# A change to a kernel

A Trainium2 kernel in Tile. Each change is traced through the code before it is run; then its result is given, and at the end why.

## The inputs

From the reference program:

~~~python
D_MODEL = 1024
BATCH = 1
SEQ = 1024
DEPTH = 2
CTX_LEN = 256
GRID_W = 64
HEAD_DIM = 64
DN_HEADS = 4
GA_HEADS = 4
GA_KV_HEADS = 2
WA_HEADS = 4
WA_KV_HEADS = 2
FT_GROUPS = 4
FT_GROUP_DIM = 64
D_MIX = (DN_HEADS + GA_HEADS + WA_HEADS) * HEAD_DIM + FT_GROUPS * FT_GROUP_DIM
DN_DIM = DN_HEADS * HEAD_DIM
DN_COLS = 4 * DN_DIM + 4 * DN_HEADS
GA_COLS = (GA_HEADS + 2 * GA_KV_HEADS) * HEAD_DIM
WA_COLS = (WA_HEADS + 2 * WA_KV_HEADS) * HEAD_DIM
FT_COLS = FT_GROUPS * FT_GROUP_DIM
IN_COLS = DN_COLS + GA_COLS + WA_COLS + FT_COLS
CONV_W = 3
DN_CHUNK = 64
Q_BLOCK = 128
WINDOW = 128
ROPE_THETA = 10000.0
FFN_HIDDEN = 256 * math.ceil(8 * D_MODEL / (3 * 256))
N_MOD = 6
EPS = 1e-6
NEG_INF = -1e30
kernel_name = 'hybrid_dit_deltanet_gqa_window_fourier'
_drawn_inputs = setup_inputs
def setup_inputs(seed: int = 0) -> dict:
    key = jax.random.key(seed)
    ks = jax.random.split(key, 22)
    f32 = jnp.float32
    def normal(k, shape, scale):
        return jax.random.normal(k, shape, f32) * scale
    def gain(k, shape):
        return 1.0 + 0.02 * jax.random.normal(k, shape, f32)
    dt = jnp.exp(jax.random.uniform(ks[11], (DEPTH, 2, DN_HEADS), f32, math.log(1e-3), math.log(1e-1)))
    return {
        'x': normal(ks[0], (BATCH, SEQ, D_MODEL), 1.0),
        'c': normal(ks[1], (BATCH, D_MODEL), 1.0),
        'ctx': normal(ks[2], (BATCH, CTX_LEN, D_MODEL), 1.0),
        'c_ctx': normal(ks[3], (D_MODEL,), 1.0),
        'norm1_g': gain(ks[4], (DEPTH, D_MODEL)),
        'norm2_g': gain(ks[5], (DEPTH, D_MODEL)),
        'w_ada': normal(ks[6], (DEPTH, D_MODEL, N_MOD * D_MODEL), 0.5 * D_MODEL ** -0.5),
        'b_ada': normal(ks[7], (DEPTH, N_MOD * D_MODEL), 0.01),
        'w_in': normal(ks[8], (DEPTH, D_MODEL, IN_COLS), D_MODEL ** -0.5),
        'dn_conv_w': normal(ks[9], (DEPTH, CONV_W, 3 * DN_DIM), CONV_W ** -0.5),
        'dn_A_log': jnp.log(jax.random.uniform(ks[10], (DEPTH, 2, DN_HEADS), f32, 1.0, 16.0)),
        'dn_dt_bias': dt + jnp.log(-jnp.expm1(-dt)),
        'dn_norm_g': gain(ks[12], (DEPTH, HEAD_DIM)),
        'ga_q_norm': gain(ks[13], (DEPTH, HEAD_DIM)),
        'ga_k_norm': gain(ks[14], (DEPTH, HEAD_DIM)),
        'wa_q_norm': gain(ks[15], (DEPTH, HEAD_DIM)),
        'wa_k_norm': gain(ks[16], (DEPTH, HEAD_DIM)),
        'wa_sink': normal(ks[17], (DEPTH, WA_HEADS), 0.5),
        'w_out': normal(ks[18], (DEPTH, D_MIX, D_MODEL), D_MIX ** -0.5),
        'w_ffn_gate': normal(ks[19], (DEPTH, D_MODEL, FFN_HIDDEN), D_MODEL ** -0.5),
        'w_ffn_up': normal(ks[20], (DEPTH, D_MODEL, FFN_HIDDEN), D_MODEL ** -0.5),
        'w_ffn_down': normal(ks[21], (DEPTH, FFN_HIDDEN, D_MODEL), FFN_HIDDEN ** -0.5),
    }
def setup_inputs(seed=0):
    import zlib
    import numpy as np
    out = dict(_drawn_inputs(seed))
    spreads = {}
    factors = {'ctx': 3.663,
     'norm1_g': 8.0,
     'norm2_g': 6.386,
     'b_ada': 3.875,
     'dn_norm_g': 8.0,
     'ga_q_norm': 8.0,
     'ga_k_norm': 8.0,
     'wa_q_norm': 8.0,
     'wa_k_norm': 8.0,
     'wa_sink': 8.0}
    for name, (base, spread) in spreads.items():
        noise = np.random.default_rng([zlib.crc32(name.encode()), seed]).standard_normal(out[name].shape)
        drawn = base * np.exp(spread * noise) if base else spread * noise
        out[name] = jnp.asarray(drawn.astype(out[name].dtype))
    for name, factor in factors.items():
        out[name] = (out[name] * factor).astype(out[name].dtype)
    return out
~~~

## The kernel

This version passes the check below. Parts that the changes do not touch are left out, as marked.

~~~python
import math
from contextlib import ExitStack
from itertools import chain, cycle
import numpy as np
import concourse.bass as bass
import concourse.tile as tile
from concourse import mybir
F32 = mybir.dt.float32
F32R = mybir.dt.float32r
BF16 = mybir.dt.bfloat16
AF = mybir.ActivationFunctionType
ALU = mybir.AluOpType
AX = mybir.AxisListType
PSUM = bass.MemoryType.PSUM
DRAM = bass.MemoryType.DRAM
D = 1024
SEQ = 1024
CTX = 256
L = 2
HID = 2816
NHID = HID // 128
EPS = 1e-6
NB = (512, 512, 256)
CT = 2
PN1, PN2, PBA, PCV, PDG, PDT, PAL, PSK, NPAR = 0, 8, 16, 64, 82, 83, 91, 99, 103
# ... lines 26 to 32 stand in the diff
        self.tc, self.nc, self.ins, self.out = tc, tc.nc, ins, out
        self.dbg = dbg or {}
        nc = tc.nc
        self.V, self.A, self.G, self.T, self.S = nc.vector, nc.scalar, nc.gpsimd, nc.tensor, nc.sync
        self.pool = ctx.enter_context(tc.tile_pool(name="sb", bufs=1))
        self.pp = ctx.enter_context(tc.tile_pool(name="ps", bufs=1, space=PSUM))
        self.dp = ctx.enter_context(tc.tile_pool(name="dr", bufs=1, space=DRAM))
        self.n = 0
        self.bufs = dict(CFG)
        self.group = None
        self.table, self.marker, self.since = None, None, []
    def nm(self, s):
        self.n += 1
        return f"{s}_{self.n}"
# ... lines 47 to 49 left out
    def t(self, tag, shape, dt=F32, bufs=None):
        return self.pool.tile(shape, dt, name=self.nm(tag), tag=tag, bufs=bufs or self.bufs.get(tag, 2))
    def u8(self, dt=F32, name="u8"):
        return self.t("u8", [128, 2048], dt)
    def s2(self, dt=F32):
        return self.t("s2", [128, 512], dt)
    def u4(self, dt=F32):
        return self.t("u4", [128, 1024], dt)
    def z4(self, dt=F32):
        return self.t("z4", [128, 1024], dt)
    def k1(self, dt=F32):
        return self.t("k1", [128, 256], dt)
    def w(self, dt=F32):
        return self.t("w", [128, 1088], dt)
# ... lines 64 to 66 left out
    def ps(self):
        return self.pp.tile([128, 512], F32, name=self.nm("b1"), tag="b1", bufs=4)
    def d1(self):
        return self.pp.tile([128, 512], F32, name=self.nm("d1"), tag="d1", bufs=2)
    def d2(self):
        return self.pp.tile([128, 2, 512], F32, name=self.nm("d2"), tag="d2", bufs=1)
# ... lines 73 to 76 left out
    def act(self, out, in_, f, **kw):
        s = TABLES.get(f)
        if s is None:
            return self.A.activation(out, in_, f, **kw)
        if s != self.table:
            m = self.A.preload_act_table_set(s)
            for o in self.since:
                self.after(m, o)
            self.table, self.marker, self.since = s, m, []
        i = self.A.activation(out, in_, f, **kw)
        self.after(i, self.marker)
        self.since.append(i)
        return i
    def after(self, i, o):
        self.tc.add_manual_dep(i.ins, o.ins.name, mybir.DependencyInfo(
            mybir.DependencyClass.NoSync, mybir.DependencyReason.DATA), reason="table set")
    def inorder(self, group):
        if self.group:
            self.after(group[0], self.group[-1])
        self.group = group
    def tt(self, out, a, b, op, eng=None):
        return (eng or self.V).tensor_tensor(out=out, in0=a, in1=b, op=op)
    def stt(self, out, a, s, b, o0, o1):
        return self.V.scalar_tensor_tensor(out=out, in0=a, scalar=s, in1=b, op0=o0, op1=o1)
    def mm(self, out, l, r, start=True, stop=True):
        return self.T.matmul(out, l, r, start=start, stop=stop)
    def split(self, src, hi, lo, lo_eng=None):
        self.A.copy(hi, src)
        self.tt(lo, src, hi.bitcast(F32), ALU.subtract, lo_eng)
    def wload(self, src, n, lo_eng=None):
        raw, hi, lo = self.w(), self.w(F32R), self.w(F32R)
        self.last = self.S.dma_start(out=raw[:, :n], in_=src)
        self.split(raw[:, :n], hi[:, :n], lo[:, :n], lo_eng or self.G)
        return hi, lo
    def consts(self):
        i = self.ins
        self.cst = self.one([128, NCST])
        self.S.dma_start(out=self.cst[:, :CRP], in_=i["cst"][:, :CRP])
        self.bcst = self.one([128, NBCST], BF16)
        self.S.dma_start(out=self.bcst, in_=i["bcst"])
# ... lines 117 to 119 left out
        self.blk = c[:, CBK:CBK + 128]
# ... lines 121 to 144 left out
        self.S.dma_start(out=cc, in_=i["cc"])
        self.cs = self.one([128, 8, 32])
# ... lines 147 to 149 left out
        for r in range(2):
            self.S.dma_start(out=self.cd[r].rearrange("(k p) -> p k", p=128), in_=self.cs[:, :, r])
# ... lines 152 to 155 left out
        for l in range(L):
# ... lines 157 to 159 left out
            self.nea.append(n)
        self.sk8, self.nsk8 = [], []
        for l in range(L):
            n = self.one([128, 4])
            self.V.tensor_scalar(out=n, in0=self.par[l][:, PSK:PSK + 4], scalar1=8.0, scalar2=None, op0=ALU.mult)
            self.sk8.append(n)
            n = self.one([128, 4])
            self.V.tensor_scalar(out=n, in0=self.sk8[-1], scalar1=-1.0, scalar2=None, op0=ALU.mult)
            self.nsk8.append(n)
        self.mod = [self.one([128, 2, 6, 8]) for _ in range(L)]
        self.mod2 = self.one([128, 2, 6, 8])
        self.am = [self.one([128, 2, 2, 8]) for _ in range(L)]
    def ada(self, l, md):
        ps = self.ps()
        src = self.ins["wada"][l]
        for k in range(8):
            raw = self.w()
            self.last = self.S.dma_start(out=raw[:, :1024], in_=src[k * 128:(k + 1) * 128, md * 1024:(md + 1) * 1024])
            for g in range(4):
                self.mm(ps[32 * g:32 * g + 32, :256], self.cs[:, k, :], raw[:, g * 256:(g + 1) * 256], k == 0, k == 7)
            yield
        m4 = self.k1()
        self.A.copy(m4, ps[:, :256])
# ... lines 183 to 191 left out
        yield
    def scales(self, l, md):
        if md in (1, 4):
            w = 0 if md == 1 else 1
            pn = self.par[l][:, (PN1, PN2)[w]:(PN1, PN2)[w] + 8]
            for r in range(2):
                self.stt(self.am[l][:, r, w, :], self.mod[l][:, r, md, :], 1.0, pn, ALU.add, ALU.mult)
    def ada_v(self, l, mds, raws):
        dump = self.t("k1", [128, 512], BF16)
        cb = [s.rearrange("p a b c -> p (a b c)") for s in self.st]
        for kh in range(2):
            for r in range(2):
                d = self.S.dma_start(out=cb[r], in_=self.cd[r:r + 1, kh * 512:kh * 512 + 512].broadcast_to([128, 512]))
                self.after(d, self.last)
            acc = (self.mod[l], self.mod2)[kh]
            for md in mds:
                for j in range(4):
                    raw = raws()
                    d = self.S.dma_start(out=raw, in_=self.ins["wadt"][l, md, kh, j])
                    self.after(d, self.last)
                    for m in range(2):
                        x = raw[:, 512 * m:512 * m + 512]
                        for r in range(2):
                            self.V.scalar_tensor_tensor(out=x if r else dump[:, :512], in0=x, scalar=1.0, in1=cb[r], op0=ALU.mult, op1=ALU.mult,
                                                        accum_out=acc[:, r, md, 2 * j + m:2 * j + m + 1])
                    yield
                if kh:
                    ba = self.par[l][:, PBA + md * 8:PBA + md * 8 + 8].unsqueeze(1).broadcast_to([128, 2, 8])
                    mod = self.mod[l][:, :, md, :]
                    self.tt(mod, mod, self.mod2[:, :, md, :], ALU.add)
                    self.tt(mod, mod, ba, ALU.add)
                    self.scales(l, md)
    def act_tiles(self, blk, dt=F32, tags=None):
        n = NB[blk]
# ... lines 226 to 233 stand in the diff
            if after:
                self.after(d, after)
        return x
    def norm(self, x, blk, l, which, h, late=False):
        n, r = NB[blk], int(blk == CT)
        ps = None
        for k in range(8):
            sq = self.s2()[:, :n]
            self.act(sq, x[k], AF.Square)
            if k if late else k % 2:
                self.tt(ss, ss, sq, ALU.add, self.V if which else self.G)
            else:
                ss = sq
            if k == 7 or (not late and k % 2):
                if ps is None:
                    ps = self.d1()[:, :n]
                self.mm(ps, self.ones, ss, late or k == 1, k == 7)
            yield
        sh = self.mod[l][:, r, 3 * which, :]
        am = self.am[l][:, r, which, :]
        rs = self.s2()[:, :n]
        self.act(rs, ps, AF.Ln, scale=1.0 / D, bias=self.eps)
        self.act(rs, rs, AF.Exp, scale=-0.5)
        if which and blk != CT:
            yield from self.operands_norm(x, blk, am, sh, rs, h)
            return
        th = tl = None
        if blk == 1:
            th, tl = {0: "y4", 1: "y4", 2: "y4"}, {0: "o4", 1: "o4"}
        hi = self.act_tiles(blk, F32R, th)[0]
        if which:
            t = self.u8(F32R).rearrange("p (k n) -> p k n", n=n)
            lo = [t[:, k] for k in range(8)]
        else:
            lo = self.act_tiles(blk, F32R, tl)[0]
        h[blk] = hi, lo
        for k in range(8):
            t = self.s2()[:, :n]
            self.stt(t, x[k], am[:, k:k + 1], rs, ALU.mult, ALU.mult)
            self.act(hi[k], t, AF.Identity, bias=sh[:, k:k + 1])
            self.stt(lo[k], t, sh[:, k:k + 1], hi[k].bitcast(F32), ALU.add, ALU.subtract)
# ... lines 275 to 298 stand in the diff
        ks = list(ks)
        out = []
        for j, k in enumerate(ks):
            a, b = first and j == 0, last and j == len(ks) - 1
            out.append(self.mm(ps, wh(k), xh(k), a, False))
            out.append(self.mm(ps, wh(k), xl(k), False, False))
            out.append(self.mm(ps, wl(k), xh(k), False, b))
        return out
    def wk(self, w, cols=128):
        return tuple((lambda k, v=t[:, :8 * cols].rearrange("p (k c) -> p k c", c=cols): v[:, k, :]) for t in w)
    def part(self, src, tile, eng=None):
        n = math.prod(src.shape[1:])
        hl = tile[:, :n], tile[:, n:2 * n]
        self.split(src, *((t.rearrange("p (c f) -> p c f", f=src.shape[2]) if len(src.shape) == 3 else t) for t in hl), eng)
        return hl
    def left(self, a, ct=False):
        (a11, a12), (a21, a22) = a
        n = math.prod(a11.shape[1:])
        eng = iter(LOS * 2)
        def add(x, y, op):
            t = self.s2()[:, :n]
            if len(x.shape) == 3:
                t = t.rearrange("p (c f) -> p c f", f=x.shape[2])
            self.tt(t, x, y, op, self.G)
# ... lines 323 to 405 stand in the diff
            for u in range(2):
                raws = [self.w()[:, :1024] for _ in range(2)]
                for e, raw in enumerate(raws):
# ... lines 409 to 415 stand in the diff
                        self.act(s, c, AF.Silu)
                    else:
                        self.tt(s, s, c, ALU.mult, self.G if j else self.V)
                for e, s in enumerate(sc):
                    if u == 0:
                        self.act(s, two[:, e, :256], AF.Silu)
                    else:
                        self.tt(s, s, two[:, e, :256], ALU.mult)
                        self.S.dma_start(out=hdc[p, :, 256 * e:256 * e + 256], in_=s)
                if 2 * p + u > 0:
                    for _ in range(3):
                        next(side, None)
            self.S.dma_start(out=hd[p], in_=sg)
# ... lines 429 to 473 stand in the diff
        for b in blks:
            ps = self.ps()[:, :NB[b]]
            self.fm(ps, w, (lambda k: h[b][0][k], lambda k: h[b][1][k]))
            evict(b, ps)
    def proj_tm(self, l, g, blks, h, evict, ab=(), bg=None):
        cols = 272 if g == 0 else 256
        src = self.ins["wt0"][l] if g == 0 else self.ins["wt"][l, g - 1]
        ws = [self.wload(src[kh], 4 * cols, self.V if CT in blks and kh else self.G) for kh in range(2)]
        ws = [[t[:, :4 * cols].rearrange("p (k c) -> p k c", c=cols) for t in w] for w in ws]
        for b in blks:
            n = 16 if b in ab else cols
            for j in range(NB[b] // 128):
                ps = self.ps()[:, :n]
                sl = slice(j * 128, (j + 1) * 128)
                for k in range(8):
                    wh, wl = ws[k // 4][0][:, k % 4, :n], ws[k // 4][1][:, k % 4, :n]
                    xh, xl = h[b][0][k][:, sl], h[b][1][k][:, sl]
                    self.mm(ps, xh, wh, k == 0, False)
                    self.mm(ps, xh, wl, False, False)
                    self.mm(ps, xl, wh, False, k == 7)
# ... lines 494 to 496 left out
    def dn_new(self, lat, l, with_o):
        s = Seq()
        s.lat, s.l, s.with_o = lat, l, with_o
        s.T, s.blks = (8, (0, 1)) if lat else (2, (CT,))
        s.ab = self.t("ab", [128, 8, 16])
        if lat:
            kq = {(a, b): self.u4().rearrange("p (j n) -> p j n", j=2) for b in range(2) for a in range(2)}
            vt = {b: self.u4().rearrange("p (a n) -> p a n", a=2) for b in range(2)}
            s.kqb = lambda a, b: kq[a, b]
            s.vtb = lambda a, b: vt[b][:, a, :]
        else:
            kq = self.u4().rearrange("p (a j n) -> p a j n", a=2, j=2)
            vv = self.u4()
            vt = vv[:, :512].rearrange("p (a n) -> p a n", a=2)
            s.o4 = [vv[:, 512:].rearrange("p (t c) -> p t c", c=256)]
            S = self.u4().rearrange("p (d s i) -> p d s i", d=2, i=64)
# ... lines 513 to 516 left out
        s.dr = [self.dram([128, 2, 768]) for _ in range(s.T)]
# ... lines 518 to 520 left out
    def blocks(self):
        for d in range(2):
            for q in range(4):
                yield d, q, slice(32 * q, 32 * q + 32), slice(32 * (q % 2), 32 * (q % 2) + 32)
    def dn_conv(self, s, m, b, ps):
        n, a = NB[b], m % 2
        dst = s.vtb(a, b) if m < 2 else s.kqb(a, b)[:, 1 if m < 4 else 0, :]
        w = self.par[s.l][:, PCV + 3 * m:PCV + 3 * m + 3]
        self.act(dst, ps, AF.Copy, scale=w[:, 1:2])
        self.stt(dst[:, 1:n], ps[:, 0:n - 1], w[:, 0:1], dst[:, 1:n], ALU.mult, ALU.add)
        self.stt(dst[:, 0:n - 1], ps[:, 1:n], w[:, 2:3], dst[:, 0:n - 1], ALU.mult, ALU.add)
        if b == 0:
            e = self.t("edge", [128, 1], bufs=4)
            self.V.tensor_copy(e, ps[:, n - 1:n])
            s.edge[m] = (e, dst)
            return
        if b == 1:
            e, d0 = s.edge.pop(m)
            self.stt(dst[:, 0:1], e, w[:, 0:1], dst[:, 0:1], ALU.mult, ALU.add)
            self.stt(d0[:, 511:512], ps[:, 0:1], w[:, 2:3], d0[:, 511:512], ALU.mult, ALU.add)
            self.act(d0, d0, AF.Silu)
        self.act(dst, dst, AF.Silu)
    def dn_l2(self, s, a, j, b):
        n = NB[b]
        x = s.kqb(a, b)[:, j, :]
        z = self.z4()
        sq, rs = z[:, :n], z[:, 512:512 + n]
        self.tt(sq, x, x, ALU.mult, self.G)
        ps = self.d1()[:, :n]
        self.mm(ps, self.blk, sq)
        self.act(rs, ps, AF.Ln, bias=self.eps)
        self.act(rs, rs, AF.Exp, scale=-0.5, bias=self.ln8 if j == 1 else 0.0)
        self.tt(x, x, rs, ALU.mult)
    def dn_gates(self, s):
        T, par = s.T, self.par[s.l]
# ... lines 556 to 561 left out
        self.V.tensor_scalar(out=u[:, :, 8:16], in0=ab[:, :, 8:16], scalar1=-1.0, scalar2=None, op0=ALU.mult)
# ... lines 563 to 567 left out
        G = sm("g_g")
        self.tt(G, u[:, :, 0:8], bc(self.nea[s.l]), ALU.mult)
        ps = self.d1()
# ... lines 571 to 573 left out
        s.G, s.BC, s.KD = G, sm("g_bc"), sm("g_kd")
# ... lines 575 to 578 left out
        for d in range(2):
            hs = slice(4 * d, 4 * d + 4)
# ... lines 581 to 588 left out
        for c in range(2):
            ph = self.d1()[:, :T * 8]
            hc = slice(64 * c, 64 * c + 64)
# ... lines 592 to 603 left out
        ps = self.d1()
# ... lines 605 to 610 left out
    def dn_gram(self, s, t, dc):
# ... lines 612 to 614 left out
        for c in range(2):
            cs = slice(64 * c, 64 * c + 64)
# ... lines 617 to 622 left out
        for a in range(2):
            cs = slice(256 + a * 128, 384 + a * 128)
# ... lines 625 to 639 left out
        self.S.dma_start(out=s.dr[t][:, :, 0:n], in_=ki[:, :, 0:n])
        self.S.dma_start(out=s.dr[t][:, :, 512:], in_=v.unsqueeze(1).broadcast_to([128, 2, 256]))
    def dn_solve(self, s):
        ns = 4 * s.T
        V = self.V
# ... lines 645 to 652 left out
        for j in range(1, 31):
            n = 31 - j
            for d in range(2):
                z, eng = zs[d].rearrange("p (r i) -> p r i", i=32), (V, V if s.lat else self.G)[d]
# ... lines 657 to 706 left out
    def dn_scan(self, s):
# ... lines 708 to 710 left out
        T, nj = s.T, 2 if s.with_o else 1
        if s.lat:
            s.o4 = [self.t("o4", [128, 1024]).rearrange("p (t c) -> p t c", c=256) for _ in range(2)]
        slot = lambda j: s.o4[j // 4][:, j % 4, :]
        half = [slice(0, 64), slice(64, 128)]
        for i in range(2 * T):
# ... lines 717 to 719 left out
            for d in range(2):
                R = half[ch[d] % 2]
                src = s.dr[ch[d] // 2][R, d, :]
# ... lines 723 to 742 left out
            for h in range(4):
                hs = slice(64 * h, 64 * h + 64)
                for d in range(2):
                    R = half[ch[d] % 2]
# ... lines 747 to 750 left out
            for a in range(2):
                for d in range(2):
                    R, cs = half[ch[d] % 2], slice(128 * a, 128 * a + 128)
# ... lines 754 to 767 left out
            if s.with_o:
                for h in range(4):
                    hs = slice(64 * h, 64 * h + 64)
                    for d in range(2):
                        R = half[ch[d] % 2]
# ... lines 773 to 784 left out
    def dn_out(self, s, zd, y):
        par, T, n = self.par[s.l], s.T, min(4, s.T)
        for G, o4 in enumerate(s.o4):
# ... lines 788 to 802 left out
            for a in range(2):
                q = p[:, a, :128 * n].rearrange("p (u q i) -> p u q i", q=4, i=64)
                for k in range(2):
# ... lines 806 to 808 left out
                    for v in range(2):
                        src = q[:, :, (0, 3)[v] if k == 0 else 1 + v, :]
# ... lines 811 to 822 left out
        self.V.tensor_scalar(out=v, in0=ms, scalar1=scale, scalar2=EPS, op0=ALU.mult, op1=ALU.add)
# ... lines 824 to 827 left out
        self.V.tensor_scalar(out=v, in0=v, scalar1=-0.5, scalar2=1.5, op0=ALU.mult, op1=ALU.add)
        self.tt(ms, y, v, ALU.mult)
    def qk_norm(self, l, ps, nh, gi, t, xn, sw, out):
# ... lines 831 to 834 left out
        self.V.tensor_reduce(out=ms, in_=h3(sw), axis=AX.X, op=ALU.add)
# ... lines 836 to 845 left out
        x4, s4 = (ap.rearrange("p (h s f) -> p h s f", s=2, f=32) for ap in (xn, sw))
        h2 = lambda ap: ap.rearrange("p (h f) -> p h f", f=32)
# ... lines 848 to 869 left out
    def kv_load(self, l, g, K):
        for b in (CT, 0, 1):
# ... lines 872 to 898 left out
            for j in range(0, nt, 2):
# ... lines 900 to 906 left out
                src = vr[:, j:j + 2].rearrange("p t (h i) -> p t h i", h=2)
# ... lines 908 to 917 left out
        ps = self.d1() if g else self.ps()
# ... lines 919 to 930 left out
    def scores(self, l, g, K, q1, q2, loc, t):
        mx = self.t("mx", [128, 4, 4])
        for h in range(4):
# ... lines 934 to 941 left out
            else:
# ... lines 943 to 945 left out
                two = self.d1().rearrange("p (e n) -> p e n", e=2)
# ... lines 947 to 949 left out
                if loc:
                    two = self.d2()
# ... lines 952 to 975 left out
        ps = (self.d1() if g else self.ps())[0:64, :128]
# ... lines 977 to 980 left out
    def attend(self, l, g, b, j, K, sc, y):
# ... lines 982 to 984 left out
        for i in range(0, len(keys), 2):
            for kv in range(2):
# ... lines 987 to 1000 left out
                P, hl = self.s2(), (self.w if g else self.u4)(F32R)
                hi, lo = hl[:, :w], hl[:, 512:512 + w]
# ... lines 1003 to 1009 left out
                for a, (kb, kt) in enumerate(kk):
                    v = K[kb][2][kt][:, kv]
                    cs = slice(256 * a, 256 * a + 256)
# ... lines 1013 to 1045 left out
    def u_load(self, l, b):
        n = NB[b] // 128
        raw, hi, lo = (x[:, :256 * n].rearrange("p (t c) -> p t c", c=256)
                       for x in (self.u4(), self.u4(F32R), self.u4(F32R)))
        self.S.dma_start(out=raw, in_=self.ud[l, b])
# ... lines 1051 to 1057 left out
    def fourier(self, l, y):
# ... lines 1059 to 1070 left out
        for e in range(2):
            pz = [self.ps() for _ in range(2)]
            uh = lambda z, t, c: ul[e][z][:, t, c * 128:(c + 1) * 128]
            for k2 in range(2):
                hi, lo = (t[:, :1024].rearrange("p (t n) -> p t n", t=2) for t in
# ... lines 1076 to 1102 left out
    def fourier_ctx(self, y):
        hi, lo = (t[:, :512].rearrange("p (t n) -> p t n", t=2) for t in self.wload(self.ins["tabc"], 512))
# ... lines 1105 to 1127 left out
    def layer(self, l, H, pre=iter(()), side=iter(())):
# ... lines 1129 to 1131 left out
        self.S.dma_start(out=self.gn, in_=i["gn"][l])
# ... lines 1133 to 1160 left out
        for m in range(8):
            if wc or m not in (2, 3, 6, 7):
                self.proj_fm(l, m, (CT,), H, z_evict(m) if m > 5 else lambda b, ps: self.dn_conv(sc, m, b, ps))
                next(pre, None)
                next(pre, None)
        for g, ev in tm:
            if wc or g in (0, 1, 3):
                self.proj_tm(l, g, (CT,), H, ev, () if wc else (0,), bg=lambda: [next(pre, None) for _ in range(2)])
        for _ in pre:
            pass
        gc = chain(self.dn_prep(sc), self.dn_solve(sc))
        for _ in range(7 if wc else 5):
            next(gc)
        sl = self.dn_new(True, l, True)
        for m in range(8):
            self.proj_fm(l, m, (0, 1), H, z_evict(m) if m > 5 else lambda b, ps: self.dn_conv(sl, m, b, ps))
            for _ in range(2):
                next(gc, None)
            for _ in range(3):
                next(side, None)
        for _ in gc:
            pass
        self.ab.update({0: sl.ab[:, 0:4], 1: sl.ab[:, 4:8]})
        l2 = self.dn_l2s(sl)
        self.proj_tm(l, 0, (0, 1), H, qev[0], bg=lambda: [next(l2, None), next(side, None)])
        for _ in side:
            pass
# ... lines 1188 to 1190 left out
        step = lambda: next(dn, None)
        for g, ev in tm[1:]:
            self.proj_tm(l, g, (0, 1), H, ev, bg=step)
        ch = self.s2()[:, :256]
        self.S.dma_start(out=ch, in_=i["chan"])
        ct = self.s2(F32R).rearrange("p (u z c) -> p u z c", u=2, z=2)
        self.chn = [ct[:, u] for u in range(2)]
        self.split(ch.rearrange("p (z c) -> p z c", z=2), self.chn[0], self.chn[1], self.V)
        if wc:
            self.fourier_ctx(y)
        for _ in self.fourier(l, y):
            step()
        for _ in self.kv_load(l, 0, K[0]):
            step()
        blks = (CT, 0, 1) if wc else (0, 1)
        xn, h2, norms = {}, {}, {}
        gate = self.mod[l][:, :, 2, :]
        def parts(b):
            yh, yl = {}, {}
            for g in (1, 2, 3, 0):
# ... lines 1211 to 1214 left out
                tag = "y4" if b == 1 and g in ((1, 2) if wc else ()) else "u4"
                hi = self.t(tag, [128, 1024], F32R)
                if b == 0 and wc:
                    if g in (1, 3):
                        low = self.u8(F32R)
                    lo = low[:, 1024:] if g in (2, 0) else low[:, :1024]
                elif b == 1 and g:
                    lo = self.t("u4" if g == 3 else "o4", [128, 1024], F32R)
                else:
                    lo = self.u8(F32R)[:, :1024] if b == 1 else self.u4(F32R)
                self.split(f, *(t.rearrange(form, k=2, n=NB[b]) for t in (hi, lo)), self.V if g in (1, 2) else self.G)
                hi, lo = (t.rearrange("p (g k n) -> p g k n", k=2, n=NB[b]) for t in (hi, lo))
                for e in range(hi.shape[1]):
                    for k in range(2):
                        yh[2 * (g // 2 * 2 + e if b == CT else g) + k] = hi[:, e, k]
                        yl[2 * (g // 2 * 2 + e if b == CT else g) + k] = lo[:, e, k]
            return (lambda k: yh[k]), (lambda k: yl[k])
        xd = {"xT": self.dp.tile([2, 4, 128, 1024], F32, name=self.nm("xd"), tag=self.nm("xd")),
              "ctxT": self.dp.tile([2, 128, 1024], F32, name=self.nm("xd"), tag=self.nm("xd"))}
# ... lines 1234 to 1247 stand in the diff
                    self.stt(xn[b][m], ps, gate[:, int(b == CT), m:m + 1], xn[b][m], ALU.mult, ALU.add)
                    if b == CT:
                        d = xd["ctxT"][m // 4].rearrange("p (k n) -> p k n", k=4)[:, m % 4]
                    else:
                        d = xd["xT"][b, m // 2].rearrange("p (k n) -> p k n", k=2)[:, m % 2]
                    self.S.dma_start(out=d, in_=xn[b][m])
                if m:
                    for b in group:
                        next(norms[b])
                for _ in range(2 * len(prev) + (m == 0)):
                    next(beside, None)
        tiles = [(g, b, j) for g in range(2) for b in blks for j in range(NB[b] // 128)]
        nt = len(tiles) // 2
        queue = [self.queries(l, *tiles[0])]
        kvl = self.kv_load(l, 1, K[1])
        for n in range(len(tiles) + 1):
            if n == nt:
                for c in range(2):
                    hi = self.nmr[0][:, 4:8]
                    for nm in self.nmr:
                        if c == 0:
                            self.A.copy(nm[:, 4:8], self.sk8[l])
                        else:
                            self.tt(nm[:, 8:12], self.sk8[l], hi.bitcast(F32), ALU.subtract)
            if n == nt - 3:
                next(kvl)
                next(kvl)
            if n == nt - 1:
                for _ in chain(dn, kvl):
                    pass
            gens = []
            if n < len(tiles) - 1:
                queue.append(self.queries(l, *tiles[n + 1]))
            if n < len(tiles):
                gens.append(self.scores(l, tiles[n][0], K[tiles[n][0]], *queue[n]))
            if n > 0:
                g, b, j = tiles[n - 1]
                gens.append(self.attend(l, g, b, j, K[g], queue[n - 1], y))
            c = 0
            while gens:
                gens = [x for x in gens if next(x, self) is not self]
                c += 1
                if c % 3 == 0:
                    step()
                    if n >= nt:
                        next(dno, None)
        for _ in dno:
            pass
        project(blks[:-1], ())
        project(blks[-1:], blks[:-1])
        for _ in norms[blks[-1]]:
            pass
        nxt = {}
        norms.clear()
        def last(b, m, x):
            if l == L - 1:
# ... lines 1304 to 1313 stand in the diff
        return nxt, chain(*norms.values())
    def dn_l2s(self, s):
        for b in s.blks:
            for a in range(2):
                for j in range(2 if s.with_o else 1):
                    self.dn_l2(s, a, j, b)
                    yield
    def dn_prep(self, s, l2=True):
        if l2:
            yield from self.dn_l2s(s)
        if s.lat:
            s.S = [self.u8().rearrange("p (s i) -> p s i", i=64) for _ in range(2)]
        self.dn_gates(s)
        yield
        dc = self.dn_decay(s, 0)
        for t in range(s.T):
            nxt = self.dn_decay(s, t + 1) if t + 1 < s.T else None
            self.dn_gram(s, t, dc)
            dc = nxt
# ... lines 1333 to 1336 left out
            yield
    def run(self):
        self.consts()
        self.qd, self.kvd, self.ud = {}, {}, {}
        z = {0: "z4", 1: "z4"}
        x = {CT: self.xload(CT, self.ins, z)}
        for md in (1, 0):
            for _ in self.ada(0, md):
                pass
        xs = {"xT": self.dp.tile([2, 4, 128, 1024], F32, name="xs", tag="xs")}
        self.xsrc = [self.ins, xs]
        H = {}
        for _ in self.norm(x[CT], CT, 0, 0, H):
            pass
        def rest():
            for b in (0, 1):
                yield from self.norm(self.xload(b, self.ins, {} if b else {**z, 2: "o4", 3: "o4"}, self.last), b, 0, 0, H)
        H, rest = self.layer(0, H, rest(),
                       self.ada_v(0, range(2, 6), lambda: self.t("u8", [128, 2048])[:, :1024]))
        self.layer(1, H, rest)
def both(*gens):
    gens = list(gens)
    while gens:
        for g in list(gens):
            try:
                yield next(g)
            except StopIteration:
                gens.remove(g)
def alt(*engs):
    it = cycle(engs)
    return lambda: next(it)
class Seq:
    pass
def _consts():
    import ml_dtypes
    p = np.arange(128)
    same = (p[:, None] // 64) == (p[None, :] // 64)
# ... lines 1374 to 1385 left out
    b[:, BDN:BDN + 128] = np.where(np.stack([f, r], 1), 0.0, -1e30).reshape(128, 128)
# ... lines 1387 to 1392 left out
    rope = np.stack([cos, -sin, sin], 1).reshape(8, 128, 3, 32).transpose(1, 0, 2, 3).reshape(128, 768)
# ... lines 1394 to 1402 left out
    tabl = tabl.reshape(2, 2, 2, 128, 512).transpose(0, 1, 3, 2, 4).reshape(2, 2, 128, 1024)
    c, s = table(CTX)
    tabc = np.concatenate([c, s], -1).reshape(2, 128, 256).transpose(1, 0, 2).reshape(128, 512)
    a = 2 * np.pi * ((q[:, None] * q[None, :]) % 64) / 64
    chan = np.zeros((128, 2, 128))
    for z, m in enumerate((np.cos(a), np.sin(a))):
        for h in range(2):
            chan[64 * h:64 * h + 64, z, 64 * h:64 * h + 64] = m / 256.0
    return {"cst": cst, "bcst": b.astype(ml_dtypes.bfloat16), "tabl": tabl.astype(np.float32),
            "tabc": tabc.astype(np.float32), "chan": chan.reshape(128, 256).astype(np.float32)}
def _layout(i):
    i = {k: np.asarray(v) for k, v in i.items()}
    o = {}
    o["xT"] = i["x"][0].T.reshape(4, 2, 128, 2, 512).transpose(3, 0, 2, 1, 4).reshape(2, 4, 128, 1024)
    o["ctxT"] = i["ctx"][0].T.reshape(2, 4, 128, 256).transpose(0, 2, 1, 3).reshape(2, 128, 1024)
    o["cc"] = np.stack([i["c"][0], i["c_ctx"]], -1).reshape(8, 128, 2).transpose(1, 0, 2).reshape(128, 16)
    o["wada"] = i["w_ada"]
    o["wadt"] = i["w_ada"].reshape(L, 2, 512, 6, 4, 2, 128).transpose(0, 3, 1, 4, 6, 5, 2).reshape(L, 6, 2, 4, 128, 1024)
    w = i["w_in"]
    def fm(w, n):
        return w.reshape(L, 8, 128, n, 128).transpose(0, 3, 2, 1, 4).reshape(L, n, 128, 1024)
    def tm(w):
        c = w.shape[-1]
        return w.reshape(L, 2, 4, 128, c).transpose(0, 1, 3, 2, 4).reshape(L, 2, 128, 4 * c)
    o["wdn"] = fm(np.concatenate([w[:, :, 512:768], w[:, :, 0:256], w[:, :, 256:512], w[:, :, 768:1024]], -1), 8)
    o["wt0"] = tm(w[:, :, 1024:1296])
# ... lines 1429 to 1436 stand in the diff
    cv = np.concatenate([cv[:, :, 512:768], cv[:, :, 0:256], cv[:, :, 256:512]], -1)
    cv = cv.reshape(L, 3, 6, 128).transpose(0, 3, 2, 1).reshape(L, 128, 18)
    dg = np.concatenate([i["dn_norm_g"]] * 2, -1).reshape(L, 128, 1)
    o["par"] = np.concatenate(
        [col(i["norm1_g"]), col(i["norm2_g"]), col(i["b_ada"]), cv, dg, row(i["dn_dt_bias"]), row(i["dn_A_log"]),
         row(i["wa_sink"])], -1)
    o["gn"] = np.concatenate([row(i[k]) for k in ("ga_q_norm", "ga_k_norm", "wa_q_norm", "wa_k_norm")], -1)
    o.update(_consts())
    return {k: np.ascontiguousarray(v) for k, v in o.items()}
def kernel(**inputs):
# ... lines 1447 to 1456 left out
    y = np.asarray(r.results[0]["yT"]).reshape(2, 4, 128, 2, 512).transpose(0, 4, 1, 3, 2)
    return np.ascontiguousarray(y).reshape(1, SEQ, D)
~~~

## The check

Each version is built for the chip and then run in the instruction-level simulator with its race detector on. The run must end, and the outputs must be finite and agree with the reference within bounds. A version can fail by a data race, a semaphore race, a deadlock, NaN or inf, wrong values, a read of memory that it has not written, or a refusal by the build. The simulator fills memory that was never written with NaN and refuses most reads of bytes that still belong to an earlier tile. Tile gives a tile its slot at its first write; tiles of one tag take their slots in the order in which the code first writes them, while other ready work may be reordered; a deadlock over slots is found when the kernel is built.

## Change 1, to the kernel above

~~~diff
--- before.py
+++ after.py
@@ -26,7 +26,7 @@
 CID, CTF, CTR, CBK, CON, CTL, CRP, NCST = 0, 128, 256, 384, 512, 640, 768, 1536
 BID, BDN, BWA, NBCST = 0, 128, 256, 640
 TABLES = {AF.Silu: "silu_and_others", AF.Exp: "natural_log_exp_and_others", AF.Ln: "natural_log_exp_and_others"}
-AHEAD, LOS = 0, (0, 1, 0, 1, 0, 1, 0, 1)
+PAIRS, LOS = 1, (0, 0, 1, 0, 0, 1, 0, 0)
 CFG = dict(u4=21, z4=4, o4=2, y4=3, u8=2, w=8, s2=6, k1=4)
 class Kern:
     def __init__(self, ctx, tc, ins, out, dbg=None):
@@ -226,8 +226,10 @@
         per = 1024 // n
         ts = [self.t((tags or {}).get(j, "u4"), [128, 1024], dt).rearrange("p (k n) -> p k n", n=n) for j in range(8 // per)]
         return [ts[k // per][:, k % per, :] for k in range(8)], ts
-    def xload(self, blk, src, tags=None, after=None):
+    def xload(self, blk, src, tags=None, after=None, tiles=None):
         x, ts = self.act_tiles(blk, tags=tags)
+        if tiles is not None:
+            tiles[blk] = [t.rearrange("p k n -> p (k n)") for t in ts]
         for j, t in enumerate(ts):
             s = src["ctxT"][j] if blk == CT else src["xT"][blk, j]
             d = self.S.dma_start(out=t, in_=s.rearrange("p (k n) -> p k n", n=NB[blk]))
@@ -275,24 +277,49 @@
             yield
     def operands_norm(self, x, b, am, sh, rs, h):
         T = h.setdefault("T", [{} for _ in range(4)])
-        h["x", b] = x
-        eng = alt(self.V, self.G)
+        eng = alt(self.V, self.V, self.G)
+        tiles = (self.t(t, [128, 1024], F32R) for t in
+                 (["y4"] * 3 + ["o4"] * 2 + ["u4"] * 7 + ["z4"] * 2 + ["u4"] * 2 + ["z4"] * 2 + ["u4"] * 2 if b else ["u4"] * 8))
         def modulated(k):
             t = self.s2()
             self.stt(t, x[k], am[:, k:k + 1], rs, ALU.mult, ALU.mult)
             self.act(x[k], t, AF.Identity, bias=sh[:, k:k + 1])
+        def part(j, name, src):
+            hi, lo = next(tiles), next(tiles)
+            self.split(src, hi, lo, eng())
+            for e in range(2):
+                T[2 * j + e][name] = tuple(v[:, 512 * e:512 * e + 512] for v in (hi, lo))
+        def sub(dst, y, z):
+            self.tt(dst, y, z, ALU.subtract, eng())
+        x0 = h["x"][0]
         if b == 0:
-            for k in range(8):
-                modulated(k)
-                T[k % 4][k // 4 * 3] = self.part(x[k], self.u4(F32R), eng())
-                yield
+            for f in range(2):
+                for j in range(2):
+                    modulated(4 * f + 2 * j)
+                    modulated(4 * f + 2 * j + 1)
+                    part(j, ("11", "21")[f], x0[2 * f + j])
+                    yield
             return
-        tiles = (self.t(t, [128, 1024], F32R) for t in ["y4"] * 3 + ["o4"] * 2 + ["u4"] * 5 + ["z4"] * 2 + ["u4"] * 6 + ["z4"] * 2)
-        for k in range(4):
-            modulated(k)
-            modulated(4 + k)
-            T[k].update(self.operands(lambda f, t: h["x", t][4 * f + k], tiles, eng))
-            yield
+        x1, t4 = h["x"][1], self.u8()
+        for j in range(2):
+            modulated(2 * j)
+            modulated(2 * j + 1)
+            sub(x0[j], x1[j], x0[j])
+            part(j, "t1", x0[j])
+        for j in range(2):
+            modulated(4 + 2 * j)
+            modulated(5 + 2 * j)
+            sub(x0[j], x1[2 + j], x0[j])
+            part(j, "t2", x0[j])
+        for j in range(2):
+            sub(t4[:, 1024 * j:1024 * j + 1024], x0[j], x0[2 + j])
+            part(j, "22", x1[2 + j])
+        for j in range(2):
+            sub(x1[j], x1[2 + j], x1[j])
+            part(j, "t3", x1[j])
+        for j in range(2):
+            part(j, "t4", t4[:, 1024 * j:1024 * j + 1024])
+        yield
     def fm(self, ps, w, x, ks=range(8), first=True, last=True):
         wh, wl = w
         xh, xl = x
@@ -323,83 +350,53 @@
             return t
         def part(x):
             return self.part(x, self.w(F32R), (self.V, self.G)[next(eng)])
-        o = [part(a11)]
+        o = {"11": part(a11), "12": part(a12)}
+        if ct:
+            o["22"], o["21"] = part(a22), part(a21)
         s1 = add(a21, a22, ALU.add)
-        o.append(part(s1))
+        o["s1"] = part(s1)
         s2 = add(s1, a11, ALU.subtract)
-        o.append(part(s2))
-        o.append(part(a12))
-        o.append(part(add(a12, s2, ALU.subtract)))
-        o.append(part(add(a11, a21, ALU.subtract)))
-        o.append(part(a22))
-        if ct:
-            o.append(part(a21))
+        o["s2"] = part(s2)
+        o["s4"] = part(add(a12, s2, ALU.subtract))
+        o["s3"] = part(add(a11, a21, ALU.subtract))
+        if not ct:
+            o["22"] = part(a22)
         return o
-    def seven(self, A, T, fill=iter(())):
-        def prod(j):
+    def seven(self, A, T, fill=lambda: None):
+        def prod(a, b):
             ps = self.ps()
             for k, t in enumerate(T):
-                (wh, wl), (xh, xl) = (v[:, 128 * k:128 * k + 128] for v in A[j]), t[j]
+                (wh, wl), (xh, xl) = (v[:, 128 * k:128 * k + 128] for v in A[a]), t[b]
                 self.mm(ps, wh, xh, k == 0, False)
                 self.mm(ps, wh, xl, False, False)
                 self.mm(ps, wl, xh, False, k == len(T) - 1)
-            next(fill, None)
             return ps
         c11, c12, c21, c22 = (self.s2() for _ in range(4))
-        self.A.copy(c11, prod(0))
-        self.A.copy(c22, prod(1))
-        self.tt(c21, c11, prod(2), ALU.add)
+        self.A.copy(c11, prod("11", "11"))
+        p2 = prod("12", "21")
+        fill()
+        self.A.copy(c22, prod("s1", "t1"))
+        self.tt(c21, c11, prod("s2", "t2"), ALU.add)
+        self.tt(c11, c11, p2, ALU.add)
         self.tt(c12, c21, c22, ALU.add, self.G)
-        self.tt(c11, c11, prod(3), ALU.add)
-        self.tt(c12, c12, prod(4), ALU.add)
-        self.tt(c21, c21, prod(5), ALU.add)
+        self.tt(c12, c12, prod("s4", "22"), ALU.add)
+        self.tt(c21, c21, prod("s3", "t3"), ALU.add)
         self.tt(c22, c22, c21, ALU.add, self.G)
-        self.tt(c21, c21, prod(6), ALU.subtract)
+        self.tt(c21, c21, prod("22", "t4"), ALU.subtract)
         return c11, c12, c21, c22
-    def operands(self, get, tiles, eng):
-        sub = lambda x, y: (self.tt(t := self.s2(), x, y, ALU.subtract, eng()), t)[1]
-        part = lambda x: self.part(x, next(tiles), eng())
-        b12 = get(0, 1)
-        t1 = sub(b12, get(0, 0))
-        o = {1: part(t1)}
-        b22 = get(1, 1)
-        t2 = sub(b22, t1)
-        o[2] = part(t2)
-        t4 = sub(t2, get(1, 0))
-        t3 = sub(b22, b12)
-        o[4] = part(b22)
-        o[5] = part(t3)
-        o[6] = part(t4)
-        return o
     def ffn(self, l, xd, blks, T, hc, last):
         i, ct = self.ins, CT in blks
         gate = self.mod[l][:, :, 5, :]
         P = NHID // 2
         hd, hdc = self.dram([P, 128, 2048]), self.dram([P, 128, 512])
         side = self.ada_v(l + 1, range(6), lambda: self.w()[:, :1024]) if l + 1 < L else iter(())
-        def plain(j, ps, A, halves, hs, n):
-            for h, a in enumerate(halves):
-                for k in range(n):
-                    (wh, wl), (xh, xl) = (v[:, 128 * k:128 * k + 128] for v in A[a]), hs(h, k)
-                    self.mm(ps, wh, xh, h == 0 and k == 0, False)
-                    self.mm(ps, wh, xl, False, False)
-                    self.mm(ps, wl, xh, False, h == 1 and k == n - 1)
-                if h == 0:
-                    yield
-        def fill(A, two, hs, n):
-            g = plain(0, two[:, 0, :256], A, (0, 3), hs, n)
-            next(g)
-            yield
-            yield
-            yield
-            for _ in g:
-                pass
-            yield
-            yield
-            yield
-            for _ in plain(1, two[:, 1, :256], A, (7, 6), hs, n):
-                pass
-            yield
+        def plain(A, two):
+            for e, tiles in enumerate((("11", "12"), ("21", "22"))):
+                for k in range(8):
+                    wh, wl = (v[:, 128 * (k % 4):128 * (k % 4) + 128] for v in A[tiles[k // 4]])
+                    self.mm(two[:, e, :256], wh, hc[0][k], k == 0, False)
+                    self.mm(two[:, e, :256], wh, hc[1][k], False, False)
+                    self.mm(two[:, e, :256], wl, hc[0][k], False, k == 7)
         for p in range(P):
             sg = self.u8()
             sc = [self.k1() for _ in range(2)] if ct else ()
@@ -409,7 +406,7 @@
                     self.last = self.S.dma_start(out=raw, in_=i["wu" if u else "wg"][l, 2 * p + e])
                 A = self.left([(t[:, :512], t[:, 512:]) for t in raws], ct)
                 two = self.d2() if ct else None
-                cs = self.seven(A, T, fill(A, two, lambda h, k: (hc[0][4 * h + k], hc[1][4 * h + k]), 4) if ct else iter(()))
+                cs = self.seven(A, T, lambda: plain(A, two) if ct else None)
                 for j, c in enumerate(cs):
                     s = sg[:, 512 * j:512 * j + 512]
                     if u == 0:
@@ -429,45 +426,57 @@
         for _ in side:
             pass
         x = {}
-        for b in blks:
-            x[b] = self.xload(b, xd, {j: "z4" for j in range(4)} if b == 1 else {})
-        per = 2 if ct else 3
-        for c0 in range(0, P, per):
-            chunk = range(c0, min(c0 + per, P))
-            n = len(chunk)
-            tags = iter(["y4"] * 3 + ["o4"] * 2 + ["u4"] * 40)
-            tiles = (self.t(t, [128, 1024], F32R) for t in tags)
-            T2, H2 = [], []
-            eng = alt(self.V, self.G)
+        ring = cycle(["u4"] * (15 if ct else 17) + ["y4"] * 3 + ["o4"] * 2)
+        tile = lambda dt=F32R: self.t(next(ring), [128, 1024], dt)
+        eng = alt(self.V, self.V, self.G)
+        for c0 in range(0, P, PAIRS):
+            chunk = range(c0, min(c0 + PAIRS, P))
+            hid, w = [], {}
             for p in chunk:
-                raw = self.u8()
-                self.S.dma_start(out=raw, in_=hd[p])
-                get = lambda h, t: raw[:, 1024 * h + 512 * t:1024 * h + 512 * t + 512]
-                o = {0: self.part(get(0, 0), next(tiles), eng()), 3: self.part(get(1, 0), next(tiles), eng())}
-                T2.append({**o, **self.operands(get, tiles, eng)})
                 if ct:
-                    rc = self.s2()
+                    hc = tile()
+                    rc = hc[:, 512:].bitcast(F32)
                     self.S.dma_start(out=rc, in_=hdc[p])
-                    H2.append(self.part(rc, next(tiles), eng()))
-            for q in range(4):
-                raws = [self.w()[:, :256 * n] for _ in range(2)]
-                for e, raw in enumerate(raws):
-                    self.last = self.S.dma_start(out=raw, in_=i["wd"][l, q, e, :, 256 * c0:256 * (c0 + n)])
-                A = self.left([[t.rearrange("p (c z f) -> p c z f", z=2, f=128)[:, :, z] for z in range(2)] for t in raws], ct)
-                two = self.d2() if ct else None
-                cs = self.seven(A, T2, fill(A, two, lambda h, k: tuple(v[:, 256 * h:256 * h + 256] for v in H2[k]), n)
-                                if ct else iter(()))
-                for j, c in enumerate(cs):
-                    m, b = 2 * q + j // 2, j % 2
-                    self.stt(x[b][m], c, gate[:, 0, m:m + 1], x[b][m], ALU.mult, ALU.add)
-                if ct:
-                    for e in range(2):
-                        m = 2 * q + e
-                        self.stt(x[CT][m], two[:, e, :256], gate[:, 1, m:m + 1], x[CT][m], ALU.mult, ALU.add)
-                if c0 + n == P:
+                    hc = self.part(rc, hc, eng())
+                for e in range(2):
+                    hi, lo = tile(), tile()
+                    raw = lo.bitcast(F32)
+                    self.S.dma_start(out=raw, in_=hd[p, :, 1024 * e:1024 * e + 1024])
+                    self.split(raw, hi, lo, eng())
+                    hid.append([tuple(v[:, 512 * b:512 * b + 512] for v in (hi, lo)) for b in range(2)])
+                    if ct:
+                        hid[-1].append(tuple(v[:, 256 * e:256 * e + 256] for v in hc))
+            raws = []
+            for j in range(2 * c0, 2 * c0 + len(hid)):
+                raws.append(tile(F32))
+                self.last = self.S.dma_start(out=raws[-1], in_=i["wd"][l, j])
+            if not x:
+                for b in blks:
+                    x[b] = self.xload(b, xd, {j: "z4" for j in range(4)} if b == 1 else {})
+            def weights(h):
+                for j, raw in enumerate(raws):
+                    w[j, h] = self.part(raw[:, 512 * h:512 * h + 512], self.w(F32R), eng())
+            def product(b, m):
+                ps = self.ps()[:, :NB[b]]
+                for j, hd_ in enumerate(hid):
+                    wh, wl = (v[:, 128 * (m % 4):128 * (m % 4) + 128] for v in w[j, m // 4])
+                    self.mm(ps, wh, hd_[b][0], j == 0, False)
+                    self.mm(ps, wh, hd_[b][1], False, False)
+                    self.mm(ps, wl, hd_[b][0], False, j == len(hid) - 1)
+                self.stt(x[b][m], ps, gate[:, int(b == CT), m:m + 1], x[b][m], ALU.mult, ALU.add)
+            if c0 + PAIRS < P:
+                for h in range(2):
+                    weights(h)
                     for b in blks:
-                        for e in range(2):
-                            last(b, 2 * q + e, x[b])
+                        for m in range(4 * h, 4 * h + 4):
+                            product(b, m)
+            else:
+                weights(0)
+                weights(1)
+                for b in blks:
+                    for m in range(8):
+                        product(b, m)
+                        last(b, m, x[b])
         return x
     def proj_fm(self, l, m, blks, h, evict):
         w = self.wk(self.wload(self.ins["wdn"][l, m], 1024, self.G))
@@ -1234,14 +1243,13 @@
         def project(group, prev):
             wload = lambda m: self.wk(self.wload(i["wout"][l, m], 1024, self.G if m % 2 and len(group) == 1 else self.V))
             for b in group:
-                xn[b] = self.xload(b, self.xsrc[l], {j: "z4" for j in range(4)} if b == 1 else {})
-            ws = [wload(m) for m in range(AHEAD)]
+                xn[b] = self.xload(b, self.xsrc[l], {j: "z4" for j in range(4)} if b == 1 else {}, tiles=h2.setdefault("x", {}))
             ys = {b: parts(b) for b in group}
             for b in group:
                 norms[b] = self.norm(xn[b], b, l, 1, h2, True)
             beside = chain(*(norms[b] for b in prev))
             for m in range(8):
-                w = ws[m] if m < len(ws) else wload(m)
+                w = wload(m)
                 for b in group:
                     ps = self.ps()[:, :NB[b]]
                     self.fm(ps, w, ys[b], ks=(2, 3, 4, 5, 6, 7, 0, 1))
@@ -1304,10 +1312,13 @@
                 self.S.dma_start(out=self.out[b, m // 2, :, (m % 2) * 512:(m % 2 + 1) * 512], in_=x[m])
                 return
             if m == 0:
-                norms[b] = self.norm(x, b, l + 1, 0, nxt, True)
+                norms[b] = self.norm(x, b, l + 1, 0, nxt)
             next(norms[b])
             if b != CT:
                 self.S.dma_start(out=self.xsrc[1]["xT"][b, m // 2].rearrange("p (k n) -> p k n", k=2)[:, m % 2], in_=x[m])
+            p = norms[{0: CT, 1: 0}[b]] if b != CT else iter(())
+            next(p, None)
+            next(p, None)
         self.ffn(l, xd, blks, h2["T"], h2.get(CT), last)
         for _ in norms.pop(CT, ()):
             pass
@@ -1429,8 +1440,7 @@
     o["wt"] = np.stack([tm(w[:, :, a:a + 256]) for a in (1296, 1552, 1808, 2064)], 1)
     o["wout"] = fm(i["w_out"], 8)
     o["wg"], o["wu"] = fm(i["w_ffn_gate"], NHID), fm(i["w_ffn_up"], NHID)
-    o["wd"] = i["w_ffn_down"].reshape(L, NHID // 2, 2, 128, 4, 2, 128).transpose(0, 4, 5, 3, 1, 2, 6).reshape(
-        L, 4, 2, 128, NHID * 128)
+    o["wd"] = i["w_ffn_down"].reshape(L, NHID, 128, 1024)
     col = lambda a: a.reshape(L, -1, 128).transpose(0, 2, 1)
     row = lambda a: np.broadcast_to(a.reshape(L, 1, -1), (L, 128, a.size // L))
     cv = i["dn_conv_w"]
~~~

### Trace

1. Hunks in order.
 - Constants: `AHEAD` goes, `PAIRS = 1` comes, `LOS` changes. `CFG` is unchanged.
 - `xload`: optional record of flattened tiles.
 - `operands_norm`: in-place differences on the x tiles; tags y4, o4, u4, z4, one u8.
 - `left`, `seven`, `plain`: dictionary names, new order; tags w, s2, PSUM b1 and d2.
 - Down projection: seven-product form replaced by plain products; tags u4/y4/o4 as a ring, w, b1.
 - `project`: no weights ahead, `h2["x"]` filled.
 - `last`: `norm` not late, the previous block's norm advanced twice per m; d1, s2, u4.
 - `_layout`: `wd` becomes [L, 22, 128, 1024].

2. Constants. `LOS * 2` gives 16 values; `left` takes 7 or 8. The only printed reads of `AHEAD` are removed. SBUF totals follow `CFG` and the shapes of each tag; no tag gets a larger tile, so there is no space sum to redo.

3. Who fills `h["x"][0]` before `operands_norm` reads it? `project` passes `tiles=h2.setdefault("x", {})` and `h2` is what `norm` gets as `h`. Tile j holds k = 2j, 2j+1. For b = 0, f = 1, j = 0: `modulated(4)`, `modulated(5)`, then `x0[2]`, stored as T[0], T[1] under "21". That is K half 1, k = 0 and 1: right.

4. Algebra for b = 1. `sub(x0[j], x1[j], x0[j])` gives t1 = B12-B11; B11 was already split. Next t2 = B22-t1, t4 = t2-B21 into the u8 tile, "22" from `x1[2 + j]`, t3 = B22-B12. The old `operands` had the same four. Is block 0 finished before its x0 is overwritten? The beside chain gets 33 steps in layer 0 and needs 1+8 for the context and 1+4 for block 0; layer 1 gets 17 and needs 5. It is finished.

5. Slots for b = 1 in layer 0. Twenty tiles are asked: t1 = 0..3, t2 = 4..7, "22" = 8..11, t3 = 12..15, t4 = 16..19. u4 before: x0 4, T of block 0 8, context hi 2, in all 14; positions 5..11 add 7, giving 21. Positions 14, 15, 18, 19 need four more. x0's four tiles have their last reads in the t2 splits and the t4 subtractions, both earlier, so four come free. Exactly 21.

6. z4 is tighter: x1 holds all four. Position 12 (t3, j = 0, hi) takes x1[2]'s slot after `sub(x1[0], x1[2], x1[0])`. Position 13 (its lo) needs another slot. x1[0] is its own source, x1[1] and x1[3] wait for the j = 1 subtraction, written later. Is this a cycle? That subtraction writes x1[1], which already has its slot, and depends only on the t1 subtraction and the "22" split. It is ready work that can be placed ahead; x1[3] is then released. Positions 16, 17 use the slots of x1[0], x1[1] after their splits. No cycle.

7. u8 = 2: the context lo holds one; `t4` takes the other once block 1's `parts` tile has been read by the projection matmuls, which do not wait for the norm. `sg` then waits for t4's splits only. Closed.

8. `seven`. Pairs are 11·11, 12·21, s1·t1, s2·t2, s4·22, s3·t3, 22·t4, matching old indices 0, 3, 1, 2, 4, 5, 6. c11 gets p2 only after `self.tt(c21, c11, prod("s2", "t2"), ALU.add)` read it. b1 banks: p2 plus s1t1 plus s2t2 live, at most 4. GpSimd additions touch c tiles in SBUF only, as the Trainium skill's PSUM page requires.

9. `plain`. e = 0 uses A11 for k 0..3 and A12 for 4..7; e = 1 uses 21, 22. Each e has its own start at k == 0 in its own 2 KiB bank of d2, so neither clears the other's written-bits.

10. w with context: 2 raw + 8 parts against 8 slots. After 11, 12, 22, 21, s1, s2 all are taken; the s4 part waits. The s3 addition needs only an s2 slot, which is available after the previous c tiles are consumed, and releases both raws. Also the 11 and 12 products and `plain` can run already. No cycle.

11. Down projection data. `sg` is ordered c11, c12, c21, c22, so `hd[p, :, 1024 * e:...]` holds hidden row block 2p+e with tokens 0 then 1; `hid[e][b]` slices 512b. The context entry lands at index 2 = CT. `wd[l, j]` is 128 hidden rows by 1024 columns; `w[j, m // 4]` sliced at 128·(m % 4) gives output block m. Trips p = 0, 5, 10 cover j = 0,1; 10,11; 20,21. Each chunk adds through `stt` into x[b][m]. Right sum.

12. Is splitting in place sound? DMA writes `lo.bitcast(F32)`; `A.copy(hi, src)` reads it, then `lo = raw - hi` reads and writes the same address element by element. Tile orders the copy before the overwrite. Every byte read by a matmul was last written by an F32R producer. The hc tile is the same: its upper half is raw, then lo; its lower half is hi. Whether a builder check would object to the earlier F32 DMA write in that tile is unknown; the printed lines do not show one.

13. Ring slots, layer 0: 15 u4 + 3 y4 + 2 o4 = 20; x takes 2+4 u4 and 4 z4, so 21 u4 are covered. Seven tiles per chunk. The last chunk starts at 70 mod 20 = 10: indices 10..14 are u4 (hc and the two hi/lo pairs), 15, 16 are y4 (raws). Layer 1: 17 u4 + 4 for x[0] = 21, six per chunk.

14. The early norms ask u4 while hid is live. Context: 6 + 5 + 4 = 15. Block 0, started during b = 1: context operands 4, x[0] 4, hid 4 (hc has its last reads in the context products), block 0 hi and lo 8, in all 20, with x[CT] released after its norm completed in b = 0's steps. It fits, and nothing in block 1's products needs a further u4. Block 1's operands come after.

15. Generator counts. `norm` not late yields 8 times, then 8 more. `next(norms[b])` runs 8 times; the helper gives up to 16 with a default. d1: the context bank is read by Ln at b = 0, m = 0, before block 0's bank is first written at m = 1. Matmuls start at k == 1 and accumulate at 3, 5, 7 in a bank of their own. `self.mod[1]` is complete since `side` was drained. Layer 1 returns before touching `norms`. Next-layer norms write fresh h tiles, not x, so the x stores stay right.

16. `project` and `_layout`. `w = wload(m)` is what `AHEAD = 0` already did. 2816·1024 reshapes to 22·128·1024.

17. Weighing. No wrong index, missing writer or slot cycle was found. The riskiest new access is the z4 allocation for t3, closed by the ready `sub(x1[j], x1[2 + j], x1[j])` of j = 1; next are the exact 21-slot u4 total and the in-place `lo.bitcast(F32)` load. The forecast is that the version passes, with residual risk in a build refusal or a slot deadlock.

Verdict before the run: it passes the check (chance of passing: 80 in 100).

### Result

The version passed the check.

## Why change 1 passed

A near version deadlocked:

~~~text
DeadlockException: Deadlock detected!
Tile z4_1941_10557 (needed by I-10559, InstTensorTensor from kernel.py::98) is waiting for a slot of tag 'z4' of pool 'sb' (bufs=4); all of that tag's slots are held by z4_1828_10082, z4_1938_10552, z4_1939_10553, z4_1940_10556.
[cut]
~~~

From that version to this one:

~~~diff
--- before.py
+++ after.py
@@ -280,5 +280,5 @@
         eng = alt(self.V, self.V, self.G)
         tiles = (self.t(t, [128, 1024], F32R) for t in
-                 (["y4"] * 3 + ["o4"] * 2 + ["u4"] * 11 + ["z4"] * 4 if b else ["u4"] * 8))
+                 (["y4"] * 3 + ["o4"] * 2 + ["u4"] * 7 + ["z4"] * 2 + ["u4"] * 2 + ["z4"] * 2 + ["u4"] * 2 if b else ["u4"] * 8))
         def modulated(k):
             t = self.s2()
@@ -301,5 +301,5 @@
                     yield
             return
-        x1 = h["x"][1]
+        x1, t4 = h["x"][1], self.u8()
         for j in range(2):
             modulated(2 * j)
@@ -313,5 +313,5 @@
             part(j, "t2", x0[j])
         for j in range(2):
-            sub(x0[2 + j], x0[j], x0[2 + j])
+            sub(t4[:, 1024 * j:1024 * j + 1024], x0[j], x0[2 + j])
             part(j, "22", x1[2 + j])
         for j in range(2):
@@ -319,5 +319,5 @@
             part(j, "t3", x1[j])
         for j in range(2):
-            part(j, "t4", x0[2 + j])
+            part(j, "t4", t4[:, 1024 * j:1024 * j + 1024])
         yield
     def fm(self, ps, w, x, ks=range(8), first=True, last=True):
@@ -427,7 +427,5 @@
             pass
         x = {}
-        for b in blks:
-            x[b] = self.xload(b, xd, {j: "z4" for j in range(4)} if b == 1 else {})
-        ring = cycle(["y4"] * 3 + ["o4"] * 2 + ["u4"] * (15 if ct else 17))
+        ring = cycle(["u4"] * (15 if ct else 17) + ["y4"] * 3 + ["o4"] * 2)
         tile = lambda dt=F32R: self.t(next(ring), [128, 1024], dt)
         eng = alt(self.V, self.V, self.G)
@@ -437,9 +435,11 @@
             for p in chunk:
                 if ct:
-                    rc = self.s2()
+                    hc = tile()
+                    rc = hc[:, 512:].bitcast(F32)
                     self.S.dma_start(out=rc, in_=hdc[p])
-                    hc = self.part(rc, tile(), eng())
+                    hc = self.part(rc, hc, eng())
                 for e in range(2):
-                    raw, hi, lo = tile(F32), tile(), tile()
+                    hi, lo = tile(), tile()
+                    raw = lo.bitcast(F32)
                     self.S.dma_start(out=raw, in_=hd[p, :, 1024 * e:1024 * e + 1024])
                     self.split(raw, hi, lo, eng())
@@ -451,4 +451,7 @@
                 raws.append(tile(F32))
                 self.last = self.S.dma_start(out=raws[-1], in_=i["wd"][l, j])
+            if not x:
+                for b in blks:
+                    x[b] = self.xload(b, xd, {j: "z4" for j in range(4)} if b == 1 else {})
             def weights(h):
                 for j, raw in enumerate(raws):
~~~

The rule comes from the code, the check's slot statement and the message: when all of its tag's slots are held, a tile gets a slot only when an earlier tile of its tag has had its last access. The tightest place is block 1 of `operands_norm` in layer 0. There u4 holds x0 (4), block 0's operands (8) and the context's hi tiles (2). Block 1 adds 11, so all four x0 slots must come back: 14 - 4 + 11 = 21.

The near version wrote t4 into x0 with `sub(x0[2 + j], x0[j], x0[2 + j])`, and its last four tiles, t4's, were z4. After x0[0] and x0[1] were released, the u4 tiles of t3 for j = 1 still needed x0[2] and x0[3]. The t4 split of j = 0 releases x0[2], which serves only t3's hi. Its lo needs x0[3], held until t4's last lo is written. That lo needs a fourth z4 slot, held by x1[1] until the t3 split ends. The message fits: `z4_1938` to `z4_1940` are likely t4's first three tiles, `z4_1941` the fourth, and `z4_1828` likely x1[1].

Here `sub(t4[:, 1024 * j:1024 * j + 1024], x0[j], x0[2 + j])` writes a u8 tile, so x0 is released before t3's u4 tiles are needed. The new tag order lets t3's first pair take x1[2] and x1[3], and t4's tiles follow t3's splits.

On a chip. No chip run of this version is shown, and a pass in the simulator leaves that open.

The trace in hindsight. The forecast was right. Steps 5 and 6 decided it: they count u4 to exactly 21, release x0 through the t4 subtractions, and follow z4 slot by slot. Step 6 is false in one phrase: the j = 1 subtraction "depends only on the t1 subtraction and the "22" split". That split only reads x1[3], as the subtraction does, so it is no dependency. The real ones include the `modulated` writes of x1[3] and x1[1]. The split only delays the release of x1[3], and the no-cycle finding stands. The build settles the slot doubts of steps 5, 6, 7, 10, 13 and 14, and the builder doubt over the F32 load left open in step 12.

To carry over. When in-place temporaries and a tag order change in a nearly full pool, list for each waiting tile which holder must be released and which later tile that holder's last reader needs. Equal totals per tag do not exclude a cycle across two tags.
